# A change to a kernel

A Trainium2 kernel in Tile. Each change is traced through the code before it is run; then its result is given, and at the end why.

## The inputs

From the reference program:

~~~python
D_MODEL = 2048
BATCH = 1
SEQ = 256
DEPTH = 2
N_A_LAYERS = max(DEPTH // 2, 1)
N_B_LAYERS = DEPTH - N_A_LAYERS
SSM_EXPAND = 2
D_INNER = SSM_EXPAND * D_MODEL
SSM_HEAD_DIM = 64
SSM_HEADS = D_INNER // SSM_HEAD_DIM
SSM_GROUPS = 8
D_STATE = 128
D_CONV = 4
CHUNK = 128
GN = SSM_GROUPS * D_STATE
CONV_DIM = D_INNER + 2 * GN
D_IN_PROJ = D_INNER + CONV_DIM + SSM_HEADS
ATT_HEAD_DIM = 64
ATT_HEADS = D_MODEL // ATT_HEAD_DIM
KV_HEADS = 4
Q_PER_KV = ATT_HEADS // KV_HEADS
Q_WIDTH = ATT_HEADS * ATT_HEAD_DIM
KV_WIDTH = KV_HEADS * ATT_HEAD_DIM
WINDOW = 128
ROT_DIM = ATT_HEAD_DIM // 4
ROPE_THETA = 500000.0
ALPHA = (2.0 * DEPTH) ** 0.25
BETA = (8.0 * DEPTH) ** -0.25
EPS = 1e-5
kernel_name = "yoco_mamba2_swa_sink_hybrid"
~~~

The reference program's inputs, by name, type and shape:

~~~text
x: float32 [1, 256, 2048]
positions: int32 [1, 256]
ln_g: float32 [2, 2048]
ln_b: float32 [2, 2048]
a_w_in: float32 [1, 2048, 10304]
a_conv_w: float32 [1, 4, 6144]
a_conv_b: float32 [1, 6144]
a_dt_bias: float32 [1, 64]
a_log: float32 [1, 64]
a_d: float32 [1, 64]
a_norm_w: float32 [1, 4096]
a_w_out: float32 [1, 4096, 2048]
kv_w: float32 [2048, 512]
kv_b: float32 [512]
b_w_in: float32 [1, 2048, 4096]
b_q_bias: float32 [1, 2048]
b_sinks: float32 [1, 32]
b_w_out: float32 [1, 2048, 2048]
~~~

## The kernel

This version passes the check below.

~~~python
import math
from contextlib import ExitStack
import concourse.bass as bass
import concourse.tile as tile
from concourse import mybir
from concourse._compat import with_exitstack
F32 = mybir.dt.float32
F32R = mybir.dt.float32r
I32 = mybir.dt.int32
U32 = mybir.dt.uint32
AF = mybir.ActivationFunctionType
ALU = mybir.AluOpType
AX = mybir.AxisListType
P = 128
S = 256
D = 2048
KT = D // P
NG = 8
DI = 4096
KT2 = DI // P
NHD = 64
EPS = 1e-5
NR, NH, NL = 5, 4, 4
AHEAD = 2
TD, TS, CB0 = 3, 5, 8
FIRST = [(0, 1), (1, 2), (2, 4), (4, 6), (6, 8), "h0", (8, 11), (11, 14), (14, 16), "h1"]
ORDER = [(0, 0, 1), (1, 0, 2), (0, 1, 4), (1, 2, 6), (0, 4, 8), (1, 6, 8), (2, 0, 8), (0, 8, 16), (1, 8, 16), (2, 8, 16)]
FW = 256 + 128 + 64
XK_AT = [13, 14, 15, 17]
ZPRI = 200
PRE = 1
CPRI = 0
OUT_AT = [[], [6, 7, 8, 9]] + [[4, 6, 8, 9]] * 5 + [[7]]
BLOCKS = list(range(10))
BLOCKS0 = [6, 7, 8, 9, 0, 1, 2, 3, 4, 5]
CB_AT, TR_AT, Y_AT, NSM = 4, 7, 9, 7
B_ORDER = [("q", 0), ("g", 0), ("q", 1), ("g", 1), ("o", 0), ("q", 2), ("g", 2), ("o", 1),
           ("q", 3), ("g", 3), ("o", 2), ("o", 3)]
RES_AT = [1, 2, 3, 4, 9, 10, 11, 12]
ALPHA = (2.0 * 2) ** 0.25
NEG = -1.0e30
TWO_PI = 2.0 * math.pi
CW1 = 6.28125
CW2 = 0.00193500518798828125
CW3 = TWO_PI - CW1 - CW2
ROUND = 12582912.0
QUANT = 1536.0
PC_CONV = 0
PC_D = PC_CONV + 48 * 5
PC_NW = PC_D + 32
PC_DTB = PC_NW + 32
PC_ALOG = PC_DTB + 1
PC_END = PC_ALOG + 1
@with_exitstack
def trunk(ctx: ExitStack, tc: tile.TileContext, A: dict, out: bass.AP, dbg=None):
    nc = tc.nc
    PSUM = bass.MemoryType.PSUM
    def pool(name, bufs=1, side=None, space=None, stack=ctx):
        kw = {"space": space} if space is not None else {}
        return stack.enter_context(
            tc.tile_pool(name=name, bufs=bufs, side=side, reuse_waits="tile", **kw)
        )
    cst = pool("cst")
    wp = pool("wp")
    mm_ps = pool("mm_ps", space=PSUM)
    ax_ps = pool("ax_ps", space=PSUM)
    dram = pool("dram", space=bass.MemoryType.DRAM)
    uid = [0]
    def nm(s):
        uid[0] += 1
        return f"{s}_{uid[0]}"
    def mm_tile():
        return mm_ps.tile([P, 512], F32, tag="mm", name=nm("mm"), bufs=4)
    def ax_tile():
        return ax_ps.tile([P, 512], F32, tag="ax", name=nm("ax"), bufs=4)
    cc = cst.tile([P, 896], F32, tag="cc", name="cc")
    ident = cc[:, 0:128]
    ones = cc[:, 128:256]
    mask_ssd = cc[:, 256:640]
    tri, anti = cc[:, 256:384], cc[:, 640:768]
    mask_a0 = cc[:, 768:896]
    pc = cst.tile([P, PC_END], F32, tag="pc", name="pc")
    eps_t = cst.tile([P, 1], F32, tag="eps", name="eps_t")
    nc.gpsimd.memset(eps_t[:], EPS)
    class Unit:
        __slots__ = ("h", "l", "parts")
        def tile(self, part, k):
            for a, k0, k1 in self.parts[part]:
                if k0 <= k < k1:
                    return a[:, (k - k0) * P : (k - k0 + 1) * P]
    WHOLE = [(0, 0, KT)]
    BROKEN = [[(0, 0, 1), (144, 1, KT)], [(1968, 0, 1), (16, 1, KT)]]
    def new_unit(places):
        u = Unit()
        u.parts = []
        for tag, n, pl in (("wh", NH, places[0]), ("wl", NL, places[1])):
            t = wp.tile([P, 2112], F32R, tag=tag, name=nm(tag), bufs=n)
            u.parts.append([(t[:, o : o + (k1 - k0) * P], k0, k1) for o, k0, k1 in pl])
        u.h, u.l = u.parts[0][0][0], u.parts[1][0][0]
        return u
    def load_half(u, src, c):
        raw = wp.tile([P, 1024], F32, tag="wr", name=nm("wr"), bufs=NR)
        nc.sync.dma_start(raw[:], src[:, c * 1024 : (c + 1) * 1024])
        return raw
    def split_half(u, raw, c, pin=False):
        for (h, k0, k1), (l, _, _) in zip(*u.parts):
            a, b = max(k0, 8 * c), min(k1, 8 * c + 8)
            if a < b:
                sl = slice((a - k0) * P, (b - k0) * P)
                v = raw[:, (a - 8 * c) * P : (b - 8 * c) * P]
                nc.scalar.activation(h[:, sl], v, AF.Copy)
                m = nc.vector.tensor_tensor(l[:, sl], v, h[:, sl].bitcast(F32), ALU.subtract)
                if pin:
                    tc.keep_in_program_order(m)
    def load_unit(src, places, pin=False):
        u = new_unit(places)
        raws = [load_half(u, src, c) for c in range(2)]
        for c in range(2):
            split_half(u, raws[c], c, pin)
        return u
    def load_first():
        us = [new_unit([WHOLE, WHOLE]) for _ in range(2)]
        raws = {}
        for piece in FIRST:
            if isinstance(piece, str):
                c = int(piece[1])
                split_half(us[1], load_half(us[1], A["wa"][1], c), c)
                continue
            k0, k1 = piece
            n = k1 - k0
            if k0 == 14:
                raw = ap.tile([P, 4 * S], F32, tag="rb", name=nm("first"), bufs=2)
            elif n < 3:
                raw = wp.tile([P, 1024], F32, tag="wr", name=nm("first"), bufs=NR)
            else:
                raw = ap.tile([P, 1536], F32, tag="e", name=nm("first"), bufs=2)
            raw = raw[:, : n * FW].rearrange("p (k c) -> p k c", c=FW)
            nc.sync.dma_start(raw, A["first"][:, k0:k1, :])
            h, l = [p[:, k0 * P : k1 * P].rearrange("p (k c) -> p k c", c=P) for p in (us[0].h, us[0].l)]
            for dh, dl, v in ((xH(k0, k1), xL(k0, k1), raw[:, :, :S]), (h, l, raw[:, :, S : S + P])):
                nc.scalar.activation(dh, v, AF.Copy)
                nc.vector.tensor_tensor(dl, v, dh.bitcast(F32), ALU.subtract)
            for k in range(k0, k1):
                raws[k] = raw[:, k - k0, :]
        return us, raws
    srcs = []
    def wo_srcs(name, j):
        return [A[name][j * 4 + i] for i in range(4)]
    for g in range(NG):
        for b in range(10):
            srcs.append(A["wa"][g * 10 + b])
            if g > 0 and b in OUT_AT[g]:
                srcs.append(A["wo"][(g - 1) * 4 + OUT_AT[g].index(b)])
        if g > 0:
            srcs += [A["wo"][(g - 1) * 4 + i] for i in range(len(OUT_AT[g]), 4)]
    srcs += wo_srcs("wo", NG - 1) + [A["wkv"][i] for i in range(4)]
    broken = set()
    for what, j in B_ORDER:
        if what == "g":
            broken.update(range(len(srcs), len(srcs) + 4))
        srcs += wo_srcs({"q": "wq", "g": "wg", "o": "wb"}[what], j)
    units = []
    used = [0]
    def load_next(n, pin=False):
        for _ in range(n):
            if len(units) == 4:
                nc.sync.dma_start(cc[:], A["cc"])
            if len(units) in XK_AT:
                i = XK_AT.index(len(units))
                v = xr[:, i % 2, i // 2 * 1024 : i // 2 * 1024 + 1024]
                tc.keep_in_program_order(
                    nc.sync.dma_start(v, A["xk"][:, i % 2, i // 2 * 1024 : i // 2 * 1024 + 1024])
                )
            units.append(load_unit(srcs[len(units)], BROKEN if len(units) in broken else [WHOLE, WHOLE], pin))
    def next_unit():
        load_next(min(used[0] + 1 + AHEAD, len(srcs)) - len(units))
        used[0] += 1
        return units[used[0] - 1]
    def mac(ps, ah, al, bh, bl, first, last, pin=False):
        for a, b, i in ((ah, bh, 0), (ah, bl, 1), (al, bh, 2)):
            m = nc.tensor.matmul(ps, a, b, start=first and i == 0, stop=last and i == 2)
            if pin:
                tc.keep_in_program_order(m)
    pending = []
    def later(n, fn):
        pending.append([n, fn])
    def tick():
        ready = []
        for it in list(pending):
            it[0] -= 1
            if it[0] <= 0:
                pending.remove(it)
                ready.append(it[1])
        for fn in ready:
            fn()
    def drain():
        while pending:
            tick()
    xp = pool("xp", side="right")
    xr = xp.tile([P, 2 * D + 120], F32, tag="xr", name="xr")[:, : 2 * D].rearrange("p (h d) -> p h d", h=2)
    a_stack = ExitStack()
    yp = pool("yp", stack=a_stack)
    w_stack = ExitStack()
    ap = pool("ap", stack=w_stack)
    class Split:
        def __init__(self, name, first, at0, at1):
            gap = (at1 - at0) % 256 // 4
            t = ap.tile([P, KT * S + 64], F32R, tag=name, name=name)
            a = at0 // 4
            b = a + first * S + gap
            self.first = first
            self.parts = [
                t[:, a : a + first * S].rearrange("p (k s) -> p k s", s=S),
                t[:, b : b + (KT - first) * S].rearrange("p (k s) -> p k s", s=S),
            ]
        def __call__(self, k0, k1):
            i = int(k0 >= self.first)
            assert i or k1 <= self.first
            o = self.first * i
            return self.parts[i][:, k0 - o : k1 - o, :]
    xH = Split("xH", 1, 0, 192)
    xL = Split("xL", 1, 64, 192)
    def pinned(m, pin):
        if pin:
            tc.keep_in_program_order(m)
    def out_unit(aH, aL, h, u, nb, first, rms=None, pin=False, c0=0, c1=512):
        ps = mm_tile()[:, : c1 - c0]
        hs = slice(h * P, (h + 1) * P)
        for k in range(4):
            ks = slice(k * 512 + c0, k * 512 + c1)
            pinned(nc.tensor.matmul(ps, aH[:, k, hs], u.h[:, ks], start=k == 0, stop=False), pin)
            pinned(nc.tensor.matmul(ps, aL[:, k, hs], u.h[:, ks], start=False, stop=False), pin)
            pinned(nc.tensor.matmul(ps, aH[:, k, hs], u.l[:, ks], start=False, stop=k == 3), pin)
        v = xr[:, h, nb * 512 + c0 : nb * 512 + c1]
        if first:
            nc.vector.scalar_tensor_tensor(v, v, ALPHA, ps, ALU.mult, ALU.add)
        elif rms is not None:
            nc.vector.scalar_tensor_tensor(v, ps, rms[:, h : h + 1], v, ALU.mult, ALU.add)
        else:
            nc.vector.tensor_tensor(v, v, ps, ALU.add)
    def out_last(aH, aL, stats, done):
        us = []
        for nb in range(4):
            us.append(next_unit())
            out_unit(aH, aL, 0, us[nb], nb, False)
            stats(0, nb)
            if nb == 0:
                out_unit(aH, aL, 1, us[nb], nb, False)
                stats(1, nb)
        done(0)
        for nb in range(1, 4):
            n = 256 if nb == 3 else 512
            for c0 in range(0, 512, n):
                out_unit(aH, aL, 1, us[nb], nb, False, None, False, c0, c0 + n)
                stats(1, nb, c0, c0 + n)
        done(1)
    def narrow(ps, u, k0, k1, pin=False):
        for k in range(k0, k1):
            ks = slice(k * P, (k + 1) * P)
            mac(
                ps[:, :S], u.h[:, ks], u.l[:, ks], xH(k, k + 1)[:, 0, :], xL(k, k + 1)[:, 0, :],
                k == 0, k == KT - 1, pin,
            )
    def first_products():
        us, raws = load_first()
        units.extend(us)
        nc.sync.dma_start(pc[:], A["pc"])
        pss = [mm_tile() for _ in range(3)]
        for i, k0, k1 in ORDER:
            if i:
                narrow(pss[i], us[i - 1], k0, k1, True)
                continue
            for k in range(k0, k1):
                for h in range(2):
                    tc.keep_in_program_order(
                        nc.tensor.matmul(
                            pss[0][64 * h : 64 * h + 64, :P], raws[k][:, S + P :], raws[k][:, h * P : (h + 1) * P],
                            start=k == 0, stop=k == KT - 1,
                        )
                    )
        return pss
    dtx = ap.tile([P, 2, NHD], F32, tag="dtx", name="dtx")
    rtk = ap.tile([P, 2, 2 * NHD], F32, tag="rtk", name="rtk")
    rscr = dram.tile([P, S], F32, tag="rscr", name="rscr")
    def make_dt(ps):
        f = [ap.tile([P, S], F32, tag="sm", name=nm("f"), bufs=NSM) for _ in range(5)]
        u, e, rec, z, w, q, dt, da = [x[:, i * P : (i + 1) * P] for x in f[:4] for i in range(2)]
        bias = pc[:, PC_DTB : PC_DTB + 1]
        aneg = ap.tile([P, 1], F32, tag="aneg", name="aneg")
        def first():
            nc.vector.tensor_scalar(u, ps[:, :P], bias, None, ALU.add)
            nc.scalar.activation(e, ps[:, :P], AF.Abs, bias=bias)
            nc.scalar.activation(e, e, AF.Exp, scale=-1.0)
            nc.scalar.activation(aneg[:], pc[:, PC_ALOG : PC_ALOG + 1], AF.Exp)
            nc.vector.tensor_scalar(aneg[:], aneg[:], -1.0, None, ALU.mult)
            nc.vector.tensor_scalar(rec, e, 0.5, 1.0, ALU.mult, ALU.add)
            nc.vector.reciprocal(rec, rec)
            nc.vector.tensor_tensor(z, e, rec, ALU.mult)
            nc.vector.scalar_tensor_tensor(w, z, 0.25, z, ALU.mult, ALU.mult)
            nc.vector.tensor_scalar(q, w, 1.0 / 15.0, None, ALU.mult)
        def second():
            ops = nc.vector
            for d in (13.0, 11.0, 9.0, 7.0, 5.0, 3.0):
                tc.keep_in_program_order(ops.scalar_tensor_tensor(q, q, 1.0 / d, w, ALU.add, ALU.mult))
            tc.keep_in_program_order(ops.scalar_tensor_tensor(q, q, 1.0, z, ALU.add, ALU.mult))
            tc.keep_in_program_order(ops.scalar_tensor_tensor(dt, u, 0.0, q, ALU.max, ALU.add))
            return third
        def third():
            ops = nc.vector
            sums = f[4][:].rearrange("p (k t) -> p k t", k=2)
            hi, lo, one = rec, q, u
            nc.gpsimd.memset(one, 1.0)
            tc.keep_in_program_order(ops.tensor_scalar(da, dt, aneg[:], None, ALU.mult))
            tc.keep_in_program_order(ops.tensor_scalar(hi, da, QUANT, None, ALU.add))
            tc.keep_in_program_order(ops.tensor_scalar(hi, hi, QUANT, None, ALU.subtract))
            tc.keep_in_program_order(ops.tensor_tensor(lo, da, hi, ALU.subtract))
            for k, v in enumerate((hi, lo)):
                tc.keep_in_program_order(
                    ops.tensor_tensor_scan(sums[:, k, :], one, v, 0.0, ALU.mult, ALU.add)
                )
            tot = ap.tile([P, 2], F32, tag="tot", name="tot")
            nc.scalar.copy(tot[64:128, :], sums[0:64, :, P - 1])
            for k in range(2):
                nc.vector.tensor_scalar(
                    sums[64:128, k, :], sums[64:128, k, :], tot[64:128, k : k + 1], None, ALU.add
                )
            nc.scalar.activation(z, sums[:, 1, :], AF.Exp)
            for h in range(2):
                r, t = slice(64 * h, 64 * h + 64), slice(h * P, (h + 1) * P)
                nc.scalar.dma_start(rscr[0:64, t], sums[r, 0, :])
                nc.scalar.dma_start(rscr[64:128, t], z[r])
            return sums, dt, f[3]
        return first, second
    def turn_dt(sums, dt, q):
        pt = ax_tile()
        for i, v in enumerate((sums[:, 0, :], sums[:, 1, :], dt)):
            nc.tensor.transpose(pt[:, i * P : (i + 1) * P], v, ident)
        nc.scalar.copy(
            rtk[:].rearrange("p c (k h) -> p k c h", k=2),
            pt[:, :256].rearrange("p (k c h) -> p k c h", k=2, c=2),
        )
        elo = q[:]
        nc.scalar.activation(
            elo[:, :128].rearrange("p (c h) -> p c h", c=2), rtk[:, :, 64:128], AF.Exp, scale=-1.0
        )
        nc.vector.tensor_tensor(
            dtx[:], pt[:, 256:384].rearrange("p (c h) -> p c h", c=2),
            elo[:, :128].rearrange("p (c h) -> p c h", c=2), ALU.mult,
        )
    def conv_silu(ps, t, dst):
        def w(i):
            c = PC_CONV + t * 5 + i
            return pc[:, c : c + 1]
        a = ap.tile([P, S], F32, tag="cv", name=nm("cv"), bufs=3)
        with tc.high_priority(CPRI):
            nc.scalar.activation(a[:], ps[:, :S], AF.Identity, scale=w(3), bias=w(4))
            for sft in (1, 2, 3):
                nc.vector.scalar_tensor_tensor(
                    a[:, sft:], ps[:, : S - sft], w(3 - sft), a[:, sft:], ALU.mult, ALU.add
                )
        nc.scalar.activation(dst, a[:], AF.Tanh)
        nc.vector.scalar_tensor_tensor(dst, dst, 1.0, a[:], ALU.add, ALU.mult)
    rbs = {}
    es = {}
    els = {}
    def scale_x(i):
        v = xr[:, i % 2, i // 2 * 1024 : i // 2 * 1024 + 1024]
        tc.keep_in_program_order(nc.scalar.activation(v, v, AF.Copy, scale=ALPHA))
    def load_decay(g, hf):
        rb = ap.tile([P, 4, S], F32, tag="rb", name=nm("rb"), bufs=2)
        h0 = g * 8 + hf * 4
        sp = g > 1 or (g, hf) == (0, 1)
        m = (nc.sync if sp else nc.gpsimd).dma_start(
            rb[:],
            rscr[h0 : h0 + 4, :]
            .rearrange("h q -> (h q)").partition_broadcast(P)
            .rearrange("p (h q) -> p h q", h=4),
        )
        if sp and g < 2:
            tc.keep_in_program_order(m)
        rbs[g, hf] = rb
    def load_low(g):
        el = ap.tile([P, 4, S], F32, tag="el", name=nm("el"), bufs=1)
        rows = rscr[64 + g * 8 : 64 + g * 8 + 8, :].rearrange("(i r) q -> r i q", r=2)
        for r in range(2):
            m = (nc.gpsimd if g == 1 else nc.sync).dma_start(
                el[64 * r : 64 * r + 64, :, :], rows[r].partition_broadcast(64)
            )
            if g == 0:
                tc.keep_in_program_order(m)
        els[g] = el
    def sum_decay(g, hf):
        rb = rbs[g, hf]
        h0 = g * 8 + hf * 4
        e = ap.tile([P, 4, 384], F32, tag="e", name=nm("e"), bufs=2)
        for h in range(4):
            for c, cols in ((0, slice(0, 256)), (1, slice(256, 384))):
                m = nc.scalar.activation(
                    e[:, h, cols], rb[:, h, c * P :], AF.Relu, scale=-1.0, bias=rtk[:, c, h0 + h : h0 + h + 1]
                )
                if g < 2:
                    tc.keep_in_program_order(m)
        es[g, hf] = e
    def exp_decay(g, hf):
        e = es[g, hf]
        nc.scalar.activation(e[:], e[:], AF.Exp, scale=-1.0)
    class G:
        pass
    gs = [G() for _ in range(NG)]
    def in_b(g, ps):
        gs[g].bt = ap.tile([P, S], F32, tag="bt", name=nm("bt"), bufs=1)
        conv_silu(ps, g * 6, gs[g].bt[:])
    def in_c(g, ps):
        gs[g].ct = ap.tile([P, S], F32, tag="ct", name=nm("ct"), bufs=1)
        conv_silu(ps, g * 6 + 1, gs[g].ct[:])
    def in_xs(g, i, ps):
        xs = ap.tile([P, S], F32, tag="sm", name=nm("xs"), bufs=NSM)
        conv_silu(ps, g * 6 + 2 + i, xs[:])
        gs[g].__dict__.setdefault("xs", {})[i] = xs
    def in_z(g, i, ps):
        z = ap.tile([P, S], F32, tag="zz", name=nm("z"), bufs=4)
        with tc.high_priority(ZPRI):
            nc.scalar.activation(z[:], ps[:, :S], AF.Tanh, scale=0.5)
            nc.vector.scalar_tensor_tensor(z[:], z[:], 1.0, ps[:, :S], ALU.add, ALU.mult)
        gs[g].__dict__.setdefault("z", {})[i] = z
    def cb(g):
        st = gs[g]
        cbm = ap.tile([P, 384], F32, tag="cbm", name=nm("cbm"), bufs=1)
        ps = ax_tile()
        nc.tensor.matmul(ps[:, :256], st.bt[:, :128], st.ct[:], start=True, stop=True)
        nc.tensor.matmul(ps[:, 256:384], st.bt[:, 128:], st.ct[:, 128:], start=True, stop=True)
        nc.vector.tensor_tensor(cbm[:], ps[:, :384], mask_ssd, ALU.mult)
        st.cbm = cbm
    def by_cb(g, hf):
        e = es[g, hf]
        nc.vector.tensor_tensor(e[:], e[:], gs[g].cbm[:].unsqueeze(1).to_broadcast([P, 4, 384]), ALU.mult)
    def tr(g):
        st = gs[g]
        st.xd = {}
        for k in range(2):
            ps = ax_tile()
            for i in (2 * k, 2 * k + 1):
                for c in range(2):
                    o = (i % 2) * S + c * P
                    nc.tensor.transpose(ps[:, o : o + P], st.xs[i][:, c * P : (c + 1) * P], ident)
            for i in (2 * k, 2 * k + 1):
                o = (i % 2) * S
                xd = ap.tile([P, 2, 2, 64], F32, tag="xd", name=nm("xd"), bufs=4)
                hh = g * 8 + 2 * i
                nc.vector.tensor_tensor(
                    xd[:], ps[:, o : o + S].rearrange("p (c h d) -> p c h d", c=2, h=2),
                    dtx[:, :, hh : hh + 2].unsqueeze(3).to_broadcast([P, 2, 2, 64]), ALU.mult,
                )
                st.xd[i] = xd
    def ymm(g):
        st = gs[g]
        st.yz = ap.tile([P, 4, S], F32, tag="yz", name=nm("yz"), bufs=1)
        for k in range(2):
            ps = ax_tile()
            for i in (2 * k, 2 * k + 1):
                o = (i % 2) * S
                xd = st.xd[i]
                for c in range(2):
                    cols = slice(o + c * P, o + S)
                    for r in range(2):
                        e = es[g, i // 2][:, 2 * (i % 2) + r, :]
                        nc.tensor.matmul(
                            ps[64 * r : 64 * r + 64, cols], xd[:, c, r, :], e[:, 256:] if c else e[:, :256],
                            start=c == 0, stop=c == 1,
                        )
            two = slice(2 * k, 2 * k + 2)
            nc.vector.tensor_tensor(
                st.yz[:, two, :], ps[:].rearrange("p (i q) -> p i q", i=2), els[g][:, two, :], ALU.mult
            )
            for i in (2 * k, 2 * k + 1):
                col = PC_D + g * 4 + i
                v = st.yz[:, i, :]
                nc.vector.scalar_tensor_tensor(v, st.xs[i][:], pc[:, col : col + 1], v, ALU.mult, ALU.add)
    def gate(g, i):
        st = gs[g]
        v = st.yz[:, i, :]
        nc.gpsimd.tensor_tensor(v, v, st.z[i][:], ALU.mult)
        q = ap.tile([P, S], F32, tag="sm", name=nm("sq"), bufs=NSM)
        nc.gpsimd.tensor_tensor(q[:], v, v, ALU.mult)
        if i == 0:
            st.ss = q
        else:
            nc.gpsimd.tensor_tensor(st.ss[:], st.ss[:], q[:], ALU.add)
        if i == 0:
            st.y = (
                yp.tile([P, 4, S], F32R, tag="yH", name=nm("yH"), bufs=2),
                yp.tile([P, 4, S], F32R, tag="yL", name=nm("yL"), bufs=2),
            )
        yH, yL = st.y
        c = PC_NW + g * 4 + i
        nc.scalar.activation(yH[:, i, :], v, AF.Copy, scale=pc[:, c : c + 1])
        nc.vector.scalar_tensor_tensor(
            yL[:, i, :], v, pc[:, c : c + 1], yH[:, i, :].bitcast(F32), ALU.mult, ALU.subtract
        )
    def norm(g):
        st = gs[g]
        ps = ax_tile()
        for h in range(2):
            nc.tensor.matmul(
                ps[:, h : h + 1], st.ss[:, h * P : (h + 1) * P], ones[:, 0:1], start=True, stop=True
            )
        r = yp.tile([P, 32], F32, tag="rms", name=nm("r"), bufs=2)[:, :2]
        nc.scalar.activation(r, ps[:, :2], AF.Ln, scale=1.0 / 2048.0, bias=eps_t[:])
        nc.scalar.activation(r, r, AF.Exp, scale=-0.5)
        st.rms = r
    def group(g):
        for b in range(10):
            u = next_unit()
            if g == 0 and b < 2:
                ps = first_ps[b + 1]
            else:
                ps = mm_tile()
                narrow(ps, u, 0, KT)
            k = BLOCKS0[b] if g == 0 else BLOCKS[b]
            if k >= 6:
                in_z(g, k - 6, ps)
            elif k >= 2:
                in_xs(g, k - 2, ps)
            else:
                (in_b, in_c)[k](g, ps)
            for fn, *a in plan.pop(10 * g + b, ()):
                fn(*a)
            if b in OUT_AT[g]:
                out_units(g - 1, [OUT_AT[g].index(b)])
        if g == NG - 1:
            out_units(g - 1, [1])
            out_units(g - 1, [2, 3])
            for t in sorted(plan):
                for fn, *a in plan[t]:
                    fn(*a)
        elif g > 0:
            out_units(g - 1, range(len(OUT_AT[g]), 4))
    def out_units(g, nbs):
        for nb in nbs:
            u = next_unit()
            for h in range(2):
                out_unit(*gs[g].y, h, u, nb, False, gs[g].rms)
    first_ps = first_products()
    dt_first, dt_second = make_dt(first_ps[0])
    dt_first()
    load_next(1, True)
    dt_sums = dt_second()
    load_next(1, True)
    dts = dt_sums()
    load_next(1, True)
    load_decay(0, 0)
    for c0, c1 in ((PC_CONV, PC_CONV + 240), (PC_NW, PC_NW + 32)):
        nc.vector.tensor_scalar(pc[:, c0:c1], pc[:, c0:c1], 0.5, None, ALU.mult)
    cs = cst.tile([P, 2, 8], F32, tag="cs", name="cs")
    sn = cst.tile([P, 2, 8], F32, tag="sn", name="sn")
    def rotary():
        posi = ap.tile([P, 2], I32, tag="posi", name="posi")
        tc.keep_in_program_order(nc.gpsimd.dma_start(posi[:], A["pos"]))
        inv = ap.tile([P, 8], F32, tag="inv", name="inv")
        tc.keep_in_program_order(nc.gpsimd.dma_start(inv[:], A["inv"]))
        posf = ap.tile([P, 2], F32, tag="posf", name="posf")
        nc.vector.tensor_copy(posf[:], posi[:])
        ang = ap.tile([P, 2, 8], F32, tag="ang", name="ang")
        nn = ap.tile([P, 2, 8], F32, tag="nn", name="nn")
        for h in range(2):
            nc.vector.tensor_scalar(ang[:, h, :], inv[:], posf[:, h : h + 1], None, ALU.mult)
        nc.vector.tensor_scalar(nn[:], ang[:], 1.0 / TWO_PI, None, ALU.mult)
        nc.vector.tensor_scalar(nn[:], nn[:], ROUND, None, ALU.add)
        nc.vector.tensor_scalar(nn[:], nn[:], ROUND, None, ALU.subtract)
        for c in (CW1, CW2, CW3):
            nc.vector.scalar_tensor_tensor(ang[:], nn[:], -c, ang[:], ALU.mult, ALU.add)
        nc.scalar.activation(sn[:], ang[:], AF.Sin)
        sh = ap.tile([P, 2, 8], F32, tag="sh", name="sh")
        nc.scalar.activation(sh[:], ang[:], AF.Sin, scale=0.5)
        nc.vector.tensor_tensor(sh[:], sh[:], sh[:], ALU.mult)
        nc.vector.tensor_scalar(cs[:], sh[:], -2.0, 1.0, ALU.mult, ALU.add)
    plan = {}
    def at(t, fn, *a):
        plan.setdefault(t, []).append((fn, *a))
    at(38, rotary)
    for g in range(NG):
        t = 10 * g
        if g == 0:
            at(TD, turn_dt, *dts)
            at(4, load_decay, 0, 1)
            at(8, load_low, 0)
            steps = TS
            pos = dict(cb=CB0, tr=12, y=13, norm=16)
        elif g == 1:
            at(10, load_decay, 1, 0)
            at(10, load_decay, 1, 1)
            at(15, load_low, 1)
            steps = 13
            pos = dict(cb=6, tr=TR_AT, y=Y_AT, norm=10 + CB_AT)
        else:
            at(t - 5, load_decay, g, 0)
            at(t - 5, load_decay, g, 1)
            at(t, load_low, g)
            steps = t - 1
            pos = dict(cb=CB_AT, tr=TR_AT, y=Y_AT, norm=10 + CB_AT)
        wide = g == 0
        if g != 1:
            at(steps, sum_decay, g, 0)
        at(steps + 1, exp_decay, g, 0)
        at(steps + 1 + wide, sum_decay, g, 1)
        at(steps + 2 + wide, exp_decay, g, 1)
        at(t + pos["cb"], cb, g)
        for hf in range(2):
            at(t + pos["cb"] + hf, by_cb, g, hf)
        at(t + pos["tr"], tr, g)
        at(t + pos["y"], ymm, g)
        if g == 0:
            at(13, sum_decay, 1, 0)
        for i in range(4):
            at(t + pos["y"], gate, g, i)
        at(t + pos["norm"], norm, g)
    for i in range(4):
        at(14 + i // 2, scale_x, i)
    for g in range(NG):
        group(g)
    w_stack.close()
    x1_stack = ExitStack()
    x1s = pool("x1s", side="right", stack=x1_stack)
    x1H = x1s.tile([P, KT, S], F32R, tag="x1H", name="x1H")
    x1L = x1s.tile([P, KT, S], F32R, tag="x1L", name="x1L")
    def norm_stats(st, h, nb, c0=0, c1=512):
        nc.vector.bn_stats(st[:, h, nb + (c0 > 0), :], xr[:, h, nb * 512 + c0 : nb * 512 + c1])
    def norm_scale(lp, st, h, n=4):
        mv = lp.tile([P, 2], F32, tag="mv", name=nm("mv"), bufs=2)
        nc.vector.bn_aggr(mv[:], st[:, h, :n, :])
        rs = lp.tile([P, 1], F32, tag="rs", name=nm("rs"), bufs=2)
        nc.scalar.activation(rs[:], mv[:, 1:2], AF.Ln, bias=eps_t[:])
        nc.scalar.activation(rs[:], rs[:], AF.Exp, scale=-0.5)
        return mv, rs
    lp = pool("lp", side="right", stack=x1_stack)
    s2 = ExitStack()
    x1p = pool("x1p", stack=s2)
    gbc = lp.tile([P, 2, KT], F32, tag="gbc", name="gbc")
    nc.gpsimd.dma_start(gbc[:], A["gbc"])
    st1 = lp.tile([P, 2, 4, 6], F32, tag="st", name="st1")
    def center(h):
        mv, rs = norm_scale(lp, st1, h)
        nmr = lp.tile([P, 1], F32, tag="nmr", name=nm("nmr"), bufs=2)
        nc.vector.tensor_scalar(nmr[:], mv[:, 0:1], rs[:], -1.0, ALU.mult, ALU.mult)
        for c in range(4):
            v = xr[:, h, c * 512 : (c + 1) * 512]
            if c % 2:
                nc.scalar.activation(v, v, AF.Identity, scale=rs[:], bias=nmr[:])
            else:
                nc.vector.tensor_scalar(v, v, mv[:, 0:1], rs[:], ALU.subtract, ALU.mult)
    def turn_x1(h, c, tp, tag, bufs):
        ps = ax_tile()
        for k in range(4):
            pinned(
                nc.tensor.transpose(
                    ps[:, k * P : (k + 1) * P], xr[:, h, c * 512 + k * P : c * 512 + (k + 1) * P], ident
                ), True,
            )
        x1 = tp.tile([P, 512], F32, tag=tag, name=nm("x1"), bufs=bufs)[:].rearrange("p (k t) -> p k t", k=4)
        for k in range(4):
            v, g_, b_ = ps[:, k * P : (k + 1) * P], *[gbc[:, i, c * 4 + k : c * 4 + k + 1] for i in range(2)]
            if c % 2:
                nc.vector.tensor_scalar(x1[:, k, :], v, g_, b_, ALU.mult, ALU.add)
            else:
                nc.scalar.activation(x1[:, k, :], v, AF.Identity, scale=g_, bias=b_)
        dst = (slice(None), slice(c * 4, c * 4 + 4), slice(h * P, (h + 1) * P))
        nc.scalar.activation(x1H[dst], x1, AF.Copy)
        nc.vector.tensor_tensor(x1L[dst], x1, x1H[dst].bitcast(F32), ALU.subtract)
    if PRE:
        tc.keep_in_program_order(nc.scalar.preload_act_table_set("natural_log_exp_and_others"))
    us = {}
    yHL, rms = gs[NG - 1].y, gs[NG - 1].rms
    for h, nb in ((0, 0), (1, 0), (0, 1), (0, 2), (0, 3), (1, 1), (1, 2), (1, 3)):
        if h == 0:
            us[nb] = next_unit()
        out_unit(*yHL, h, us[nb], nb, False, rms, True)
        norm_stats(st1, h, nb)
        if nb == 3:
            center(h)
        for c in {(1, 2): (0, 1), (1, 3): (2, 3)}.get((h, nb), ()):
            turn_x1(0, c, x1p, "x1", 2)
    s2.close()
    a_stack.close()
    bp = pool("bp")
    snk = bp.tile([P, 64], F32, tag="snk", name="snk")[:, :32]
    nc.gpsimd.dma_start(snk, A["snk"].partition_broadcast(P))
    def bias_row(src):
        t = bp.tile([P, 512], F32, tag="bias", name=nm("bias"), bufs=2)
        nc.gpsimd.dma_start(t[:], src.partition_broadcast(P))
        return t
    def rope(v, h, n):
        c = cs[:, h : h + 1, :].to_broadcast([P, n, 8])
        s = sn[:, h : h + 1, :].to_broadcast([P, n, 8])
        t = bp.tile([P, 4, 8, 8], F32, tag="rt", name=nm("rt"), bufs=1)
        x1, x2 = v[:, :, 0:8], v[:, :, 8:16]
        a, b, d, e = [t[:, i, :n, :] for i in range(4)]
        nc.vector.tensor_tensor(a, x1, c, ALU.mult)
        nc.vector.tensor_tensor(b, x2, s, ALU.mult)
        nc.vector.tensor_tensor(d, x2, c, ALU.mult)
        nc.vector.tensor_tensor(e, x1, s, ALU.mult)
        nc.vector.tensor_tensor(x1, a, b, ALU.subtract)
        nc.vector.tensor_tensor(x2, d, e, ALU.add)
    def x_stat(ps, h, u, ui, pin=False):
        for k in range(4):
            kk = ui * 4 + k
            ks = slice(k * 512, (k + 1) * 512)
            hs = slice(h * P, (h + 1) * P)
            pinned(nc.tensor.matmul(ps[:], x1H[:, kk, hs], u.h[:, ks], start=kk == 0, stop=False), pin)
            pinned(nc.tensor.matmul(ps[:], x1L[:, kk, hs], u.h[:, ks], start=False, stop=False), pin)
            pinned(nc.tensor.matmul(ps[:], x1H[:, kk, hs], u.l[:, ks], start=False, stop=kk == KT - 1), pin)
    kT = bp.tile([P, 4, S], F32, tag="kT", name="kT")
    vt = bp.tile([P, 2, S], F32, tag="vt", name="vt")
    kvb = bias_row(A["kvb"])
    kv_u = []
    for h in range(2):
        ps = mm_tile()
        for ui in range(4):
            if h == 0:
                kv_u.append(next_unit())
            x_stat(ps, h, kv_u[ui], ui, h == 0)
            if h == 0:
                for c in ((), (), (0, 1), (2, 3))[ui]:
                    turn_x1(1, c, bp, "pt", 4)
        kd = bp.tile([P, 4, 2, 64], F32, tag="qt", name=nm("kd"), bufs=2)
        nc.vector.tensor_tensor(
            kd[:, :, 0, :], ps[:, :256].rearrange("p (j d) -> p j d", j=4),
            kvb[:, :256].rearrange("p (j d) -> p j d", j=4), ALU.add,
        )
        nc.vector.tensor_tensor(vt[:, h, :], ps[:, 256:], kvb[:, 256:], ALU.add)
        rope(kd[:, :, 0, :], h, 4)
        nc.gpsimd.tensor_copy(kd[:, :, 1, :], kd[:, :, 0, :])
        def ktr(h=h, kd=kd):
            pt = ax_tile()
            for j in range(4):
                nc.tensor.transpose(
                    pt[:, j * P : (j + 1) * P], kd[:, j, :, :].rearrange("p a d -> p (a d)"), ident
                )
            nc.scalar.copy(kT[:, :, h * P : (h + 1) * P], pt[:].rearrange("p (j t) -> p j t", j=4))
        later(2, ktr)
    def residual(c, h):
        if h == 0:
            for i, n in enumerate(("lng", "lnb")):
                gb1[i] = bp.tile([P, 512], F32, tag=f"gb{i}", name=nm("gb1"), bufs=1)
                nc.gpsimd.dma_start(gb1[i][:], A[n][0, c * 512 : (c + 1) * 512].partition_broadcast(P))
        v = xr[:, h, c * 512 : (c + 1) * 512]
        tc.keep_in_program_order(nc.vector.tensor_tensor(v, v, gb1[0][:], ALU.mult))
        nc.vector.tensor_tensor(v, v, gb1[1][:], ALU.add)
    gb1 = {}
    for c in range(4):
        for h in range(2):
            later(RES_AT[2 * c + h], lambda c=c, h=h: residual(c, h))
    qT = {}
    sg = {}
    os_ = {}
    def q_block(j):
        pss = [mm_tile(), mm_tile()]
        qb = bias_row(A["qb"][j * 512 : (j + 1) * 512])
        for ui in range(4):
            u = next_unit()
            for h in range(2):
                x_stat(pss[h], h, u, ui)
            tick()
        for h in range(2):
            qt = bp.tile([P, 8, 64], F32, tag="qt", name=nm("qt"), bufs=2)
            qf = qt[:].rearrange("p a d -> p (a d)")
            nc.vector.tensor_tensor(qf, pss[h][:], qb[:], ALU.add)
            rope(qt[:], h, 8)
            def qtr(h=h, qf=qf):
                pt = ax_tile()
                for p_ in range(4):
                    nc.tensor.transpose(
                        pt[:, p_ * P : (p_ + 1) * P], qf[:, p_ * P : (p_ + 1) * P], ident
                    )
                q2 = bp.tile([P, 4, P], F32, tag="qT", name=nm("qT"), bufs=2)
                nc.scalar.activation(
                    q2[:], pt[:].rearrange("p (a t) -> p a t", a=4), AF.Copy, scale=0.125
                )
                qT[j, h] = q2
            later(1, qtr)
    def gate_block(j):
        t = bp.tile([P, 4, S], F32, tag="sg", name=nm("sg"), bufs=2)
        sg[j] = t
        for p_ in range(4):
            u = next_unit()
            ps = mm_tile()
            for k in range(KT):
                mac(ps[:, :S], u.tile(0, k), u.tile(1, k), x1H[:, k, :], x1L[:, k, :], k == 0, k == KT - 1)
            tick()
            nc.scalar.activation(t[:, p_, :], ps[:, :S], AF.Tanh, scale=0.5)
            nc.vector.scalar_tensor_tensor(
                t[:, p_, :], t[:, p_, :], 1.0, ps[:, :S], ALU.add, ALU.mult
            )
    def attend(j, h):
        nk = P * (h + 1)
        q2 = qT[j, h]
        p = bp.tile([P, 8, P], F32, tag=f"p{h}", name=nm("p"), bufs=1)
        per = 512 // nk
        for b in range(0, 4, per):
            pss = [ax_tile(), ax_tile()]
            for i in range(per):
                for par in range(2):
                    rows = slice(64 * par, 64 * par + 64)
                    nc.tensor.matmul(
                        pss[par][:, i * nk : (i + 1) * nk], q2[rows, b + i, :], kT[rows, j, :nk],
                        start=True, stop=True,
                    )
            for par in range(2):
                v = p[:, par * 4 + b : par * 4 + b + per, :]
                if h == 0:
                    nc.vector.tensor_tensor(
                        v, pss[par][:].rearrange("p (a k) -> p a k", a=per),
                        mask_a0.unsqueeze(1).to_broadcast([P, per, P]), ALU.add,
                    )
                    continue
                two = pss[par][:].rearrange("p (a c k) -> p a c k", a=per, c=2)
                nc.scalar.copy(v, two[:, :, 1, :])
                nc.vector.copy_predicated(
                    v, mask_a0.bitcast(U32).unsqueeze(1).to_broadcast([P, per, P]), two[:, :, 0, :]
                )
        sk = snk[:, j * 8 : j * 8 + 8]
        sm = bp.tile([P, 8, 8], F32, tag="sm", name=nm("sm"), bufs=2)
        mx, ng, rs, es, ri = [sm[:, i, :] for i in range(5)]
        nc.vector.tensor_reduce(mx, p[:], AX.X, ALU.max)
        nc.vector.tensor_tensor(mx, mx, sk, ALU.max)
        nc.vector.tensor_scalar(ng, mx, -1.0, None, ALU.mult)
        nc.vector.tensor_tensor(es, sk, ng, ALU.add)
        nc.scalar.activation(es, es, AF.Exp)
        for r in range(8):
            nc.scalar.activation(
                p[:, r, :], p[:, r, :], AF.Exp, bias=ng[:, r : r + 1], accum_out=rs[:, r : r + 1]
            )
        nc.vector.tensor_tensor(rs, rs, es, ALU.add)
        nc.vector.reciprocal(ri, rs)
        nc.vector.tensor_tensor(p[:], p[:], ri.unsqueeze(2).to_broadcast([P, 8, P]), ALU.mult)
        pts = {}
        def turn_p():
            for par in range(2):
                pt = ax_tile()
                for a in range(4):
                    nc.tensor.transpose(pt[:, a * P : (a + 1) * P], p[:, par * 4 + a, :], ident)
                for kc in range(h + 1):
                    t = bp.tile([P, 512], F32, tag="pt", name=nm("pt"), bufs=4)
                    if h:
                        nc.vector.tensor_tensor(
                            t[:].rearrange("p (a q) -> p a q", a=4), pt[:].rearrange("p (a q) -> p a q", a=4),
                            (anti, tri)[kc].unsqueeze(1).to_broadcast([P, 4, P]), ALU.mult,
                        )
                    elif par:
                        nc.scalar.copy(t[:], pt[:])
                    else:
                        nc.vector.tensor_copy(t[:], pt[:])
                    pts[kc, par] = t
        def pv():
            ov = ax_tile()
            for kc in range(h + 1):
                for par in range(2):
                    nc.tensor.matmul(
                        ov[64 * par : 64 * par + 64, :], vt[:, kc, j * 64 : j * 64 + 64], pts[kc, par][:],
                        start=kc == 0, stop=kc == h,
                    )
            o = bp.tile([P, 4, P], F32, tag="o", name=nm("o"), bufs=1)
            hs = slice(h * P, (h + 1) * P)
            nc.vector.scalar_tensor_tensor(
                o[:], ov[:].rearrange("p (a t) -> p a t", a=4), 0.5, sg[j][:, :, hs], ALU.mult, ALU.mult
            )
            if j not in os_:
                os_[j] = (
                    bp.tile([P, 4, S], F32R, tag="oH", name=nm("oH"), bufs=2),
                    bp.tile([P, 4, S], F32R, tag="oL", name=nm("oL"), bufs=2),
                )
            oH, oL = os_[j]
            nc.scalar.activation(oH[:, :, hs], o[:], AF.Copy)
            nc.vector.tensor_tensor(oL[:, :, hs], o[:], oH[:, :, hs].bitcast(F32), ALU.subtract)
        last = j == 3
        later(3, turn_p)
        later(4 if last or h else 6, pv)
        if h == 0:
            later(1 if last else 3, lambda: attend(j, 1))
    for what, j in B_ORDER[:-1]:
        if what == "q":
            q_block(j)
            later(2, lambda j=j: attend(j, 0))
        elif what == "g":
            gate_block(j)
        else:
            for nb in range(4):
                u = next_unit()
                for h in range(2):
                    out_unit(*os_[j], h, u, nb, j == 0)
                tick()
    drain()
    x1_stack.close()
    gp = pool("gp", side="right")
    gb2 = [gp.tile([P, D], F32, tag=f"gb{i}", name=f"gb2_{i}") for i in range(2)]
    nc.gpsimd.dma_start(gb2[0][:], A["lng"][1].partition_broadcast(P))
    nc.gpsimd.dma_start(gb2[1][:], A["lnb"][1].partition_broadcast(P))
    st2 = bp.tile([P, 2, 5, 6], F32, tag="st", name="st2")
    def done2(h):
        mv, rs = norm_scale(bp, st2, h, 4 + h)
        if h:
            dg = bp.tile([P, P], F32, tag="dg", name="dg")
            ends = (512, 512, 256, 0)
            pss = [ax_tile()[:, :n] for n in ends[:3]]
            for c, ps in enumerate(pss):
                nc.tensor.matmul(ps, ident, gb2[1][:, c * 512 : c * 512 + ends[c]], start=True, stop=False)
            nc.scalar.activation(dg[:], ident, AF.Copy, scale=rs[:])
            ts = []
            for c in range(4):
                sl = slice(c * 512, (c + 1) * 512)
                t = bp.tile([P, 512], F32, tag="pt", name=nm("t"), bufs=4)
                nc.vector.scalar_tensor_tensor(
                    t[:], xr[:, h, sl], mv[:, 0:1], gb2[0][:, sl], ALU.subtract, ALU.mult
                )
                ts.append(t)
                if ends[c]:
                    sl = slice(c * 512, c * 512 + ends[c])
                    nc.tensor.matmul(pss[c], dg[:], t[:, : ends[c]], start=False, stop=True)
                    nc.scalar.copy(xr[:, h, sl], pss[c])
                    nc.scalar.dma_start(out[h * P : (h + 1) * P, sl], xr[:, h, sl])
            for c in (3, 2):
                sl = slice(c * 512 + ends[c], (c + 1) * 512)
                nc.vector.scalar_tensor_tensor(
                    xr[:, h, sl], ts[c][:, ends[c] :], rs[:], gb2[1][:, sl], ALU.mult, ALU.add
                )
                nc.sync.dma_start(out[h * P : (h + 1) * P, sl], xr[:, h, sl])
            return
        for c in range(4):
            sl = slice(c * 512, (c + 1) * 512)
            v = xr[:, h, sl]
            t = bp.tile([P, 512], F32, tag="pt", name=nm("t"), bufs=4)
            nc.vector.scalar_tensor_tensor(
                t[:], v, mv[:, 0:1], gb2[0][:, sl], ALU.subtract, ALU.mult
            )
            nc.scalar.activation(t[:], t[:], AF.Copy, scale=rs[:])
            nc.gpsimd.tensor_tensor(v, t[:], gb2[1][:, sl], ALU.add)
            nc.sync.dma_start(out[h * P : (h + 1) * P, sl], v)
    if PRE:
        tc.keep_in_program_order(nc.scalar.preload_act_table_set("natural_log_exp_and_others"))
    out_last(*os_[3], lambda *a: norm_stats(st2, *a), done2)
def _layout(inputs):
    import numpy as np
    f = {k: np.asarray(v) for k, v in inputs.items()}
    c = np.ascontiguousarray
    a = {}
    x = f["x"][0]
    a["xt"] = c(x.T.reshape(KT, P, S).transpose(1, 0, 2))
    a["xk"] = c(x.reshape(2, P, D).transpose(1, 0, 2))
    def wstat(w):
        k, n = w.shape
        return c(w.reshape(k // P, P, n // P, P).transpose(2, 1, 0, 3).reshape(n // P, P, k))
    def xstat(w, per, n):
        k, m = w.shape
        return c(
            w.reshape(k // (per * P), per, P, m // n, n).transpose(3, 0, 2, 1, 4).reshape(-1, P, per * n)
        )
    w = f["a_w_in"][0]
    o_xs, o_b, o_c, o_dt = DI, 2 * DI, 2 * DI + 1024, 2 * DI + 2048
    order = []
    for g in range(NG):
        blk = [o_b + g * P, o_c + g * P]
        blk += [o_xs + g * 512 + i * P for i in range(4)]
        blk += [g * 512 + i * P for i in range(4)]
        order += [blk[k] for k in (BLOCKS0 if g == 0 else BLOCKS)]
    cols = np.concatenate([np.arange(s, s + P) for s in order])
    a["wa"] = wstat(w[:, cols])
    wdt = w[:, o_dt:].reshape(KT, P, NHD).transpose(1, 0, 2)
    a["first"] = np.concatenate([a.pop("xt"), a["wa"][0].reshape(P, KT, P), wdt], 2)
    conv = np.concatenate([f["a_conv_w"][0], f["a_conv_b"]], 0)
    corder = []
    for g in range(NG):
        corder += [o_b - DI + g * P, o_c - DI + g * P] + [g * 512 + i * P for i in range(4)]
    cv = np.stack([conv[:, s : s + P] for s in corder], 0).transpose(2, 0, 1).reshape(P, 240)
    dsk = np.repeat(f["a_d"][0], 64).reshape(32, P).T
    nw = f["a_norm_w"][0].reshape(32, P).T
    two = lambda v: np.concatenate([v, v])[:, None]
    a["pc"] = c(np.concatenate([cv, dsk, nw, two(f["a_dt_bias"][0]), two(f["a_log"][0])], 1))
    wo = f["a_w_out"][0]
    a["wo"] = xstat(wo, 4, 512).reshape(4, NG, P, 2048).transpose(1, 0, 2, 3).reshape(32, P, 2048)
    a["lng"], a["lnb"] = f["ln_g"], f["ln_b"]
    a["gbc"] = c(np.stack([f[k][0].reshape(KT, P).T for k in ("ln_g", "ln_b")], 1))
    a["wkv"] = xstat(f["kv_w"], 4, 512)
    a["kvb"] = f["kv_b"]
    wi = f["b_w_in"][0]
    a["wq"] = xstat(wi[:, :D], 4, 512)
    a["wg"] = wstat(wi[:, D:])
    a["qb"] = f["b_q_bias"][0]
    a["snk"] = f["b_sinks"][0].reshape(4, 4, 2).transpose(0, 2, 1).reshape(32)
    wb = f["b_w_out"][0]
    a["wb"] = xstat(wb, 4, 512).reshape(4, 4, P, 2048).transpose(1, 0, 2, 3).reshape(16, P, 2048)
    a["pos"] = c(f["positions"][0].reshape(2, P).T)
    inv = (np.float64(500000.0) ** (-np.arange(0, 16, 2) / 16.0)).astype(np.float32)
    a["inv"] = np.tile(inv[None], (P, 1))
    i = np.arange(P)
    cc = np.zeros((P, 896), np.float32)
    cc[:, 0:128] = np.eye(P)
    cc[:, 128:256] = 1.0
    tri = (i[None, :] >= i[:, None]).astype(np.float32)
    cc[:, 256:384] = tri
    cc[:, 384:512] = 1.0
    cc[:, 512:640] = tri
    cc[:, 640:768] = 1.0 - tri
    cc[:, 768:896] = np.where(i[None, :] <= i[:, None], 0.0, NEG)
    a["cc"] = cc
    return {k: c(v) for k, v in a.items()}
def kernel(**inputs):
    import concourse.bacc as _bacc
    import concourse.tile as _tile
    from concourse import mybir as _mybir
    from concourse.bass_utils import run_bass_kernel_spmd as _run
    nc = _bacc.Bacc("TRN2", target_bir_lowering=False, num_devices=1)
    arrays, args = {}, {}
    for name, a in _layout(inputs).items():
        arrays[f"in_{name}"] = a
        args[name] = nc.dram_tensor(
            f"in_{name}", a.shape, _mybir.dt.from_np(a.dtype), kind="ExternalInput"
        ).ap()
    out = nc.dram_tensor("out_0", (S, D), _mybir.dt.float32, kind="ExternalOutput").ap()
    with _tile.TileContext(nc) as tc:
        trunk(tc, args, out)
    r = _run(nc, [arrays], core_ids=[0])
    return r.results[0]["out_0"].reshape(1, S, D)
~~~

## The check

Each version is built for the chip and then run in the instruction-level simulator with its race detector on. The run must end, and the outputs must be finite and agree with the reference within bounds. A version can fail by a data race, a semaphore race, a deadlock, NaN or inf, wrong values, a read of memory that it has not written, or a refusal by the build. The simulator fills memory that was never written with NaN and refuses most reads of bytes that still belong to an earlier tile. Tile gives a tile its slot at its first write; tiles of one tag take their slots in the order in which the code first writes them, while other ready work may be reordered; a deadlock over slots is found when the kernel is built.

## Change 1, to the kernel above

~~~diff
--- before.py
+++ after.py
@@ -578,6 +578,8 @@
     def at(t, fn, *a):
         plan.setdefault(t, []).append((fn, *a))
     at(38, rotary)
+    for i, t in enumerate((11, 11, 12, 13)):
+        at(t, scale_x, i)
     for g in range(NG):
         t = 10 * g
         if g == 0:
@@ -614,8 +616,6 @@
         for i in range(4):
             at(t + pos["y"], gate, g, i)
         at(t + pos["norm"], norm, g)
-    for i in range(4):
-        at(14 + i // 2, scale_x, i)
     for g in range(NG):
         group(g)
     w_stack.close()
~~~

### Trace

1. The diff, hunk by hunk.
 - Hunk 1 adds, after `at(38, rotary)`, a loop that registers `scale_x(0)` and `scale_x(1)` at plan time 11, `scale_x(2)` at 12 and `scale_x(3)` at 13.
 - Hunk 2 removes the old registration `at(14 + i // 2, scale_x, i)`, that is times 14, 14, 15, 15.
 - The buffer touched is `xr` (pool `xp`, tag "xr"), four pieces indexed by `i % 2` and `i // 2 * 1024`. There is no new tag, shape, PSUM bank or operand kind.

2. What `scale_x` does. `v = xr[:, i % 2, i // 2 * 1024 : i // 2 * 1024 + 1024]` followed by `nc.scalar.activation(v, v, AF.Copy, scale=ALPHA)`. It reads and rewrites its piece in place, fp32 in SBUF, a legal ScalarE operand. Piece 0 is row half 0, columns 0:1024; piece 1 is half 1, 0:1024; piece 2 is half 0, 1024:2048; piece 3 is half 1, 1024:2048. The pieces are disjoint.

3. Who writes those bytes first? The only earlier writer is `load_next`: `if len(units) in XK_AT:` with `XK_AT = [13, 14, 15, 17]`, which issues a sync DMA from `A["xk"]` into piece `XK_AT.index(len(units))`. So piece 0 is loaded when unit 13 is about to be appended, piece 1 at unit 14, piece 2 at unit 15, piece 3 at unit 17.

4. When are those units loaded? `first_products` extends `units` by 2, and three `load_next(1, True)` calls bring it to 5 before `group(0)`. `next_unit` calls `load_next(min(used[0] + 1 + AHEAD, ...) - len(units))` with AHEAD = 2.
 - used 0: 3 - 5 is negative, nothing is loaded. used 2: 5 - 5 = 0. used 3: 6 - 5 = 1, so unit 5 is loaded.
 - From there call n loads unit n + 2.
 - Unit 13 is loaded by call 11, unit 14 by call 12, unit 15 by call 13, unit 17 by call 15.

5. Does call number equal plan time here? `group(0)` makes ten calls, since `OUT_AT[0]` is empty and its tail branch needs `g > 0`. `OUT_AT[1] = [6, 7, 8, 9]`, so the first extra `next_unit` comes after b = 6 of group 1. For times 0 to 16, call n is therefore made at time n, and `plan.pop(10 * g + b, ())` runs after that call.

6. The old times: DMAs for pieces 0 to 3 are traced at 11, 12, 13, 15; scales at 14, 14, 15, 15. Each scale follows its DMA, piece 3 in the very same step. This agrees with the count in step 4.

7. The new times, piece by piece.
 - Piece 0: DMA in call 11, scale at 11 after it. Tile sees a write followed by a read and orders them. Closed.
 - Piece 1: scale at 11, DMA in call 12. The scale is traced first.
 - Piece 2: scale at 12, DMA in call 13. Traced first.
 - Piece 3: scale at 13, DMA in call 15. Traced first, by two steps.

8. Could something hold the early scale back until the DMA? Dependencies follow traced accesses, so a read traced before the write becomes a write-after-read: the DMA waits for the scale. Both are also wrapped in `tc.keep_in_program_order`. Nothing turns the pair around.

9. Could another instruction have filled piece 1? The later users of `xr` are `out_unit` (first called at time 16), `norm_stats`, `center`, `turn_x1` and beyond. `load_first` stages in "wr", "rb" and "e", never in `xr`. `xp` is opened with `side="right"` before any other right-side pool, so no earlier tile lay there either. The bytes of piece 1 are never written when ScalarE reads them, so they hold NaN fill.

10. What follows if that read were let through? The in-place write is NaN, then the DMA overwrites it with raw `xk`. Pieces 1, 2 and 3 would end finite but without ALPHA, and `out_unit` would add the layer's output to an unscaled residual. That would be wrong values, behind the read.

11. Remaining places. Deadlock: the early scale of piece 1 waits for no DMA into its own piece, and the DMA waits only for that scale; no cycle appears. Race: Tile orders both directions. At times 12 and 13 the scales go ahead of `tr`, `ymm` and the gates, touching none of their tiles. Space is unchanged.

12. Ranking. The first fault, met on every schedule, is `scale_x(1)` at time 11 reading `xr[:, 1, 0:1024]` before its load is issued in call 12; pieces 2 and 3 repeat it. The NaN that this read would produce, and the missing ALPHA, are consequences. The forecast is a failure by a read of memory never written.

Verdict before the run: it reads memory that it has not written, or goes out of bounds (chance of passing: 2 in 100).

### Result

The version read memory that it had not written, or went out of bounds.

~~~text
RuntimeError: Attempt to read data for sbuf tensor xr_76 (id: 9) accessed memory that's uninitialized
~~~

## Trying a fix

Step 12 found it: the message's uninitialized `xr_76` is the `xr` tile, and `scale_x(1)` at time 11 reads it before call 12 loads piece 1. Each scale must follow its load, issued in calls 11, 12, 13 and 15; moving the scales leaves the loads alone.

~~~diff
--- before.py
+++ after.py
@@ -579,5 +579,5 @@
         plan.setdefault(t, []).append((fn, *a))
     at(38, rotary)
-    for i, t in enumerate((11, 11, 12, 13)):
+    for i, t in enumerate((11, 12, 13, 15)):
         at(t, scale_x, i)
     for g in range(NG):
~~~

Each load is traced in `next_unit` before the plan of the same time runs, so all four scales read written bytes and carry ALPHA before `out_unit` at time 16. Pieces 0 to 2 still scale earlier than before the change. No tile or byte is added. The remaining risk is a pinned scale that waits on ScalarE for its DMA amid the weight splits; a scale traced in the same step as its load already passed for piece 3. Chance of passing: 94 in 100.

The patched version passed the check.

The pass confirms that with every scale traced after its load nothing unwritten is read and the outputs agree; the patched version was not run on a chip. It cures the fault. Against the change it gives up one step for pieces 1 and 2, and piece 3 returns to 15, its time before the change. Issuing the loads earlier through `XK_AT` is the other place to mend. The cause gives piece 1 as read; the message names no piece.

## Why change 1 failed

Each `scale_x(i)` must follow the DMA that fills its piece of `xr`. The rule comes from `load_next`, which issues that DMA when `len(units)` reaches `XK_AT[i]`. In the original kernel the plan times 14, 14, 15 and 15 put each scale after its DMA.

The values on a chip would be wrong too (not run). Tile orders the later DMA after the earlier-traced scale, so raw `xk` replaces the result and three quarters of the residual lacks `ALPHA`.

The trace in hindsight. The forecast was right. Steps 4 and 7 decide it, and they recount correctly. Step 11 overstates: "the DMA waits only for that scale". The DMA is also wrapped in `tc.keep_in_program_order`, so the code gives it a further ordering request beside the scale; the absence of a cycle was not shown in full there. The result settles the read of unwritten bytes. The missing `ALPHA` of step 10 was not run, and the patched version does not have it, since its DMAs at 11, 12, 13 and 15 each precede their scale.

To carry over. When an operation that reads a loaded buffer, in place or not, moves earlier in a plan, recompute the step at which each piece's load is issued from the prefetch counter, and require the load to be traced first for every piece, not just the first.
